# Transformer block: adaptive norms, two attention branches, top-2 mixture of experts

A Trainium2 kernel in Tile, and a series of changes to it. Each change is traced through the code, then its result is given.

The kernel computes one block for 256 tokens of width 1024: adaptive norm, two attention branches, an output projection, a mixture of 32 experts and a final RMS norm. Weights stream through a hand-managed SBUF arena, where `feed` starts the next DMA as soon as a piece is free, and many matmul results go through the four one-bank `wk` slots of `psw`. Experts run in batches of four: one-hot matrices gather up to 32 tokens per expert into `xe`, and `combine` adds the weighted outputs onto the residual rows held in the four PSUM banks of `y`. Assignments beyond 32 per expert are handled by a dynamic loop in `overflow`. Dependencies between tiles are tracked automatically, while marked blocks fix the order of PE and DVE to that of the code.

## The inputs

The reference program's inputs, by name, type and shape:

~~~text
x: float32 [1, 256, 1024]
c: float32 [1, 1024]
w_ada: float32 [1, 1024, 6144]
b_ada: float32 [1, 6144]
norm1_g: float32 [1, 1024]
w_in: float32 [1, 1024, 5120]
lambda_q1: float32 [1, 64]
lambda_k1: float32 [1, 64]
lambda_q2: float32 [1, 64]
lambda_k2: float32 [1, 64]
diff_subln_g: float32 [1, 128]
w_proj_moba: float32 [1, 512, 1024]
w_proj_diff: float32 [1, 512, 1024]
w_out: float32 [1, 1024, 1024]
norm2_g: float32 [1, 1024]
w_group: float32 [1, 1024, 4]
b_group: float32 [1, 4]
w_expert: float32 [1, 1024, 32]
b_expert: float32 [1, 32]
w_gate: float32 [1, 32, 1024, 512]
w_up: float32 [1, 32, 1024, 512]
w_down: float32 [1, 32, 512, 1024]
final_g: float32 [1024]
~~~

## The kernel

This version passes the check below. Parts that the changes do not touch are left out, as marked.

~~~python
from contextlib import ExitStack
import numpy as np
import concourse.bass as bass
import concourse.tile as tile
from concourse import mybir
from concourse.bass import ds
from concourse._compat import with_exitstack
F32 = mybir.dt.float32
F32R = mybir.dt.float32r
BF = mybir.dt.bfloat16
I32 = mybir.dt.int32
U32 = mybir.dt.uint32
AF = mybir.ActivationFunctionType
OP = mybir.AluOpType
AX = mybir.AxisListType
PSUM = bass.MemoryType.PSUM
D = 1024
S = 256
KC = 8
NE = 32
FE = 512
EPS = 1e-6
NEG = -1e30
LAM_INIT = 0.8 - 0.6 * 1.0
SLOT = 8192
NSLOT = 26.75
NOV = 15
OV_AT = NE - 3
FGP = 512
VE_SPLITS = range(0, 12, 2)
ROPE_GP = ()
XTRA = 3
UNITS = ((4, (4,)), (3, (5,)), (5, (8, 9)), (6, (6,)), (7, (7,)), (8, (10,)), (9, (11,)))
DMA_SCRATCH = 1024
PLACES = {"x": 25, "xH": 24, "xL": 23, "xn": 22, "xT": 21, "hT": 20, "wsp0": 14, "cpad": 26,
# ... lines 36 to 41 left out
def constants():
    inv = (np.float32(1.0) / (np.float32(10000.0) ** (np.arange(0, 64, 2, dtype=np.float32) / np.float32(64)))).astype(np.float32)
    ang = np.arange(S, dtype=np.float32)[:, None] * inv[None, :]
    cos = np.cos(ang).astype(np.float32)
    sin = np.sin(ang).astype(np.float32)
    c = np.concatenate([cos, cos, -sin, sin], axis=1)
    return np.ascontiguousarray(c.reshape(2, 128, 2, 64).transpose(1, 0, 2, 3))
class Arena:
    def __init__(self, nc, size):
        self.nc = nc
        self.base = (nc.sbuf_base + 31) // 32 * 32
        nc.alloc_sbuf_tensor("arena", [128, self.base - nc.sbuf_base + size], mybir.dt.uint8)
        self.free = [(0, size)]
        self.n = 0
    def at(self, off, shape, dt, name):
        self.n += 1
        cols = int(np.prod(shape))
        t = self.nc.alloc_sbuf_tensor_at(f"{name}_{self.n}", [128, cols], dt, offset=self.base + off).ap()
        if len(shape) > 1:
            names = "abcde"[:len(shape)]
            t = t.rearrange(f"p ({' '.join(names)}) -> p {' '.join(names)}", **dict(zip(names[1:], shape[1:])))
        return t
# ... lines 64 to 77 left out
    def take(self, off, size):
        (o, n), = [f for f in self.free if f[0] <= off and off + size <= f[0] + f[1]]
        self.free.remove((o, n))
        self.free.extend(f for f in ((o, off - o), (off + size, o + n - off - size)) if f[1])
        self.free.sort()
        return off, size
# ... lines 84 to 94 left out
def tile_block(ctx: ExitStack, tc: tile.TileContext, d, out):
# ... lines 96 to 99 left out
    cp = ctx.enter_context(tc.tile_pool(name="cp", bufs=1))
    small = ctx.enter_context(tc.tile_pool(name="small", bufs=2))
    psw = ctx.enter_context(tc.tile_pool(name="psw", bufs=4, space=PSUM))
    acc_es = ExitStack()
    psa = acc_es.enter_context(tc.tile_pool(name="psa", bufs=4, space=PSUM))
    def wk(name):
        return psw.tile([128, 512], F32, tag="wk", name=name)
    def v3(ap, k):
        return ap.rearrange("p (k n) -> p k n", k=k)
    def kp(ap):
        return ap.rearrange("(k p) n -> p k n", p=128)
    held = {}
    def room(name, size):
        if name not in held:
            held[name] = ar.take(int(PLACES[name] * SLOT), size) if name in PLACES else ar.get(size, True)
            assert held[name] is not None, (name, ar.free)
    def big(name, shape, dt=F32):
        room(name, 4 * int(np.prod(shape)))
        return ar.at(held[name][0], shape, dt, name)
    wanted = []
    def want(name, size):
        wanted.append((name, size))
    def drop(name):
        ar.put(held.pop(name))
    def cut(name, size):
        o, n = held[name]
        held[name] = (o, n - size)
        ar.put((o + n - size, size))
    class Turn:
        def __init__(self, name, size, bufs):
            self.name, self.size, self.bufs, self.i = name, size, bufs, 0
            room(name, size * bufs)
        def new(self, shape, dt=F32, name=None):
            off = held[self.name][0] + self.size * (self.i % self.bufs)
            self.i += 1
            return ar.at(off, shape, dt, name or self.name)
    WIDTHS = (256, 256, 256, 256)
    LAST = tuple((sum(WIDTHS[:i]), w) for i, w in enumerate(WIDTHS))
    order = []
    def both(kind, *units):
        for n in units:
            order.extend((kind, n, h) for h in range(2))
# ... lines 142 to 159 left out
    def feed():
        while wanted:
            name, size = wanted[0]
            r = ar.get(size, True)
            if r is None:
                return
            held[name] = r
            wanted.pop(0)
        while state["i"] < len(order) and (state["i"] == 0 or order[state["i"] - 1] != state["end"]):
            u = order[state["i"]]
            kind, n, h = u
            shape = [4, 512]
            if kind == "gu":
                shape = [2, 2, 512]
            elif kind == "adc":
                shape = [8, 256]
            elif kind == "winq":
                shape = [2, 512]
            elif kind == "dn":
                shape = [2, 1024] if n < NE - 1 else [4, LAST[h][1]]
            r = ar.get(4 * int(np.prod(shape)))
            if r is None:
                return
            t = ar.at(r[0], shape, F32, kind)
            rows, cols = slice(512 * h, 512 * h + 512), slice(512 * n, 512 * n + 512)
            if kind == "gu":
                rows = slice(256 * h, 256 * h + 256)
                sp.dma_start(t[:, 0], kp(d["w_gate"][0, n, rows, :]))
                sp.dma_start(t[:, 1], kp(d["w_up"][0, n, rows, :]))
            elif kind == "adc":
                c = D * n + 256 * h
                sp.dma_start(t, kp(d["w_ada"][0, :, c:c + 256]))
            elif kind == "winq":
                sp.dma_start(t, kp(d["w_in"][0, 256 * h:256 * h + 256, cols]))
            elif kind == "dn" and n < NE - 1:
                sp.dma_start(t, kp(d["w_down"][0, n, 256 * h:256 * h + 256, :]))
            elif kind == "dn":
                c, w = LAST[h]
                sp.dma_start(t, kp(d["w_down"][0, n, :, c:c + w]))
            else:
                src = {"ada": "w_ada", "win": "w_in", "wpm": "w_proj_moba", "wpd": "w_proj_diff", "wo": "w_out"}[kind]
                sp.dma_start(t, kp(d[src][0, rows, cols]))
            held[u] = r
            got[u] = t
            state["i"] += 1
            if extras and state["i"] > XTRA:
                extras.pop(0)()
            if u == state["end"]:
                return
    def upto(u):
        state["end"] = u
        feed()
    def done(u):
        del got[u]
        drop(u)
    crow = cp.tile([KC, 128], F32, name="crow")
    vrow, wrow = big("vrow", [128])[0:R_N], big("wrow", [128])[0:R_M]
    gp.memset(wrow, 0.0)
    def row_load(eng, dst, n):
        eng.dma_start(dst, d[n].rearrange("(k p) -> k p" if n == "final_g" else "o (k p) -> (o k) p", p=128))
# ... lines 220 to 240 left out
    io128 = cp.tile([128, 128], F32, name="io128")
    gp.iota(io128, pattern=[[1, 128]], base=0, channel_multiplier=0, allow_small_or_imprecise_dtypes=True)
    pix = cp.tile([128, 1], F32, name="pix")
    gp.iota(pix, pattern=[[1, 1]], base=0, channel_multiplier=1, allow_small_or_imprecise_dtypes=True)
    ident = cp.tile([128, 128], F32, name="ident")
    ve.tensor_scalar(ident, io128, pix, None, op0=OP.is_equal)
    ones = cp.tile([128, 128], F32, name="ones")
    ve.memset(ones, 1.0)
    nhalf = cp.tile([128, 1], F32, name="nhalf")
    ve.memset(nhalf, -0.5)
    cpad = big("cpad", [KC, 32])
    ccol = cp.tile([128, KC], F32, name="ccol")
    gp.memset(cpad, 0.0)
    oneb = cp.tile([128, 128], BF, name="oneb")
    gp.memset(oneb, 1.0)
    def warm(n, ps):
        for _ in range(n):
            te.matmul(ps, oneb, oneb[:, None, :].to_broadcast([128, 4, 128]), start=True, stop=True,
                      skip_group_check=True)
    def rstd(ss, n, name):
        w = ss.shape[-1]
        m = small.tile([128, 8], F32, tag="r_m", bufs=3, name=name + "m")[:, :w]
        y = small.tile([128, 8], F32, tag="r_y", bufs=4, name=name + "y")[:, :w]
        u = small.tile([128, 8], F32, tag="r_u", bufs=3, name=name + "u")[:, :w]
# ... lines 265 to 274 left out
    vec = cp.tile([128, R_N], F32, name="vec")
    gb1 = cp.tile([128, 2, KC], F32, name="gb1")
    def columns(rows, n, name):
        p = wk(name)
        te.transpose(p[:, :n], rows, ident[:n, :n])
        return p[:, :n]
    def scale_base(i, g, b):
        ve.scalar_tensor_tensor(gb1[:, i, :], vec[:, b:b + 8], 1.0, g, op0=OP.add, op1=OP.mult)
    modT = cp.tile([128, 5, KC], F32, name="modT")
    parts = {}
    turns["part"] = Turn("part", 2048, 2)
    def ada_part(part, w, k0):
        for j in range(w.shape[1]):
            k = k0 + j
            if k == 0:
                ve.tensor_scalar(part, w[:, j, :], ccol[:, k:k + 1], None, op0=OP.mult)
            else:
                ve.scalar_tensor_tensor(part, w[:, j, :], ccol[:, k:k + 1], part, op0=OP.mult, op1=OP.add)
# ... lines 293 to 315 left out
    def ada_ve(u):
        parts[u] = turns["part"].new([512])
        for h in range(2):
            ada_part(parts[u], got[("ada", u, h)], 4 * h)
            done(("ada", u, h))
            feed()
# ... lines 322 to 341 left out
    def rows_of(q, i, k0, n, width=128):
        for k in range(n):
            te.matmul(q[:, 128 * k:128 * k + 128], modT[:, i, k0 + k:k0 + k + 1].to_broadcast([128, width]), ident,
                      start=True, stop=True, skip_group_check=True)
    manual = ExitStack()
    manual.enter_context(tc.manual_schedule(engines={mybir.EngineType.PE}))
    ss1 = cp.tile([128, 2], F32, name="ss1")
    wps = wk("warm")
    warm(12, wps)
    sc.activation(ccol, columns(crow, KC, "crow"), AF.Silu)
    sc.activation(cpad[:, :, 0], ccol, AF.Copy)
    for t in range(2):
        ve.scalar_tensor_tensor(xn[:, t, :], x_sb[:, t, :], 1.0, x_sb[:, t, :], op0=OP.mult, op1=OP.mult,
                                accum_out=ss1[:, t:t + 1])
        rs1 = rstd(ss1[:, t:t + 1], D, f"rs1{t}")
        ve.tensor_scalar(xn[:, t, :], x_sb[:, t, :], rs1, None, op0=OP.mult)
        for g in range(2):
# ... lines 359 to 362 left out
            if g:
                sc.activation(o, v3(p, 4), AF.Copy)
            else:
                ve.tensor_copy(o, v3(p, 4))
    ve.tensor_copy(vec, columns(vrow, R_N, "vec_ps"))
    scale_base(0, vec[:, R_N1:R_N1 + 8], R_B + 8)
    def make_h(k0):
        for k in range(k0, k0 + 2):
            ve.tensor_scalar(hT[:, k, :], xT[:, k, :], modT[:, 0, k:k + 1], modT[:, 1, k:k + 1],
                             op0=OP.mult, op1=OP.add)
            sc.activation(xH[:, k, :], hT[:, k, :], AF.Copy)
            ve.tensor_sub(xL[:, k, :], hT[:, k, :], xH[:, k, :].bitcast(F32))
    nsplit = [0]
    def split(w, k0, n, name):
        t = turns["wsp"].new([2, n, 512], F32R, name)
        wh, wl = t[:, 0], t[:, 1]
        sc.activation(wh, w[:, k0:k0 + n, :], AF.Copy)
        eng = ve if nsplit[0] in VE_SPLITS else gp
        nsplit[0] += 1
        eng.tensor_sub(wl, w[:, k0:k0 + n, :], wh.bitcast(F32))
        return wh, wl
    def piece(acc, chunk, lh, ll, k0, last, ts=(0, 1)):
        wh, wl = chunk
        n = wh.shape[1]
        for k in range(n):
            for t in ts:
                s = slice(128 * t, 128 * t + 128)
                te.matmul(acc[t], lh[:, k0 + k, s], wh[:, k, :], start=k0 + k == 0, stop=False)
                te.matmul(acc[t], ll[:, k0 + k, s], wh[:, k, :], start=False, stop=False)
                te.matmul(acc[t], lh[:, k0 + k, s], wl[:, k, :], start=False, stop=last and k == n - 1)
    def half(acc, u, lh, ll, h, last, tail=False):
        w = got[u]
        chunks = []
        for c in range(4):
            chunks.append(split(w, c, 1, f"{u[0]}{u[1]}{u[2]}{c}"))
            if not tail:
                piece(acc, chunks[c], lh, ll, 4 * h + c, last and c == 3)
        for t in range(2) if tail else ():
            for c in range(4):
                piece(acc, chunks[c], lh, ll, 4 * h + c, last and c == 3, (t,))
        done(u)
        feed()
    def accs(name):
        return [psa.tile([128, 512], F32, tag="acc", name=f"{name}_{t}") for t in range(2)]
    def product(units, lh, ll, name, tail=False):
        acc = accs(name)
        for h, u in enumerate(units):
            last = h == len(units) - 1
            if last and tail:
                turns["wsp"].bufs, turns["wsp"].i = 4, 0
                cut("wsp", held["wsp"][1] - 2 * SLOT)
            half(acc, u, lh, ll, h, last, tail and last)
        return acc
    def in_proj(u):
        return product([("win", u, 0), ("win", u, 1)], xH, xL, f"in{u}")
    ada_first(0)
    ada_first_sum(0)
    acck, accq, accv = accs("ink"), accs("inq"), [wk(f"inv{t}") for t in range(2)]
    warm(4, acck[0])
    make_h(0)
    upto(("winq", 2, 3))
# ... lines 424 to 444 left out
    p_t = Turn("p", 1536, 4)
    pt_t = Turn("pt", 1536, 3)
    omf = big("omf", [4, S])
    upto(None)
    gp.memset(mask[:, 0:128], 0.0)
    ve.tensor_scalar(mask[:, 128:256], io128, pix, -NEG, op0=OP.is_gt, op1=OP.mult)
    def rope(acc, dst, nm, scale=1.0):
        for t in range(2):
            a = rope_t.new([512])
            b = rope_t.new([512])
            src = v3(acc[t], 8)
            bv = v3(b, 8)
            ve.tensor_tensor(v3(a, 8), src, cs[:, t, 0, None, :].to_broadcast([128, 8, 64]), op=OP.mult)
            for i in range(2):
                si = cs[:, t, 1, None, 32 * i:32 * i + 32].to_broadcast([128, 8, 32])
                ve.tensor_tensor(bv[:, :, 32 * i:32 * i + 32], src[:, :, 32 - 32 * i:64 - 32 * i], si, op=OP.mult)
            (gp if nm in ROPE_GP else ve).tensor_tensor(a, a, b, op=OP.add)
            p = wk(f"rt{nm}{t}")
            for c in range(4):
                te.transpose(p[:, 128 * c:128 * c + 128], a[:, 128 * c:128 * c + 128], ident)
            sc.activation(dst[:, :, 128 * t:128 * t + 128], v3(p, 4), AF.Copy, scale=scale)
    rope(acck, qkm[:, 1], "km")
    rope(accq, qkm[:, 0], "qm", -0.125)
    for t in range(2):
        sc.activation(vm[:, t, :], accv[t], AF.Copy)
    wge = cp.tile([128, KC, 40], F32, name="wge")
    bge = cp.tile([1, 40], F32, name="bge")
# ... lines 472 to 476 left out
    wec = cp.tile([128, R_M], F32, name="wec")
    ve.tensor_copy(wec, columns(wrow, R_M, "wec_ps"))
    scale_base(1, wec[:, R_N2:R_N2 + 8], R_B + 32)
    gsub = cp.tile([128, 1], F32, name="gsub")
    ve.tensor_scalar(gsub, wec[:, R_SUB:R_SUB + 1], 1.0 - LAM_INIT, None, op0=OP.mult)
    lpr = cp.tile([64, 2], F32, name="lpr")
    ve.tensor_tensor(lpr, wec[0:64, R_LAM:R_LAM + 4:2], wec[0:64, R_LAM + 1:R_LAM + 4:2], op=OP.mult)
    lam_ps = wk("lam_ps")
    te.matmul(lam_ps[:, 0:2], ones[0:64, :], lpr, start=True, stop=True)
    nlam = cp.tile([128, 4], F32, name="nlam")
    sc.activation(nlam[:, 0:2], lam_ps[:, 0:2], AF.Exp)
# ... lines 488 to 490 left out
    TQ = ((0, slice(0, 128), slice(0, 128)), (1, slice(128, 384), slice(0, 256)))
    def softmax(qk, c, nm):
        s = [wk(f"s{nm}{c}{r}") for r in range(2)]
        for t, cols, keys in TQ:
            for r in range(2):
                rows = slice(64 * r, 64 * r + 64)
                te.matmul(s[r][:, cols], qk[rows, 0, c, 128 * t:128 * t + 128], qk[rows, 1, c, keys],
                          start=True, stop=True)
        res = []
        for r in range(2):
            p = p_t.new([384])
            m = small.tile([128, 4], F32, tag="sm", bufs=6, name=f"m{nm}{c}{r}")
            for t, cols, keys in TQ:
                ve.tensor_tensor_reduce(p[:, cols], s[r][:, cols], mask[:, 128 - 128 * t:], 1.0, 3e38, op0=OP.add, op1=OP.min,
                                        accum_out=m[:, t:t + 1])
                sc.activation(p[:, cols], p[:, cols], AF.Exp, bias=m[:, t:t + 1], scale=-1.0,
                              accum_out=m[:, 2 + t:3 + t])
            ve.reciprocal(m[:, 2:4], m[:, 2:4])
            res.append((p, m))
        return res
    def transpose_p(p, nm):
        q = wk(f"pt{nm}")
        for i in range(3):
            te.transpose(q[:, 128 * i:128 * i + 128], p[:, 128 * i:128 * i + 128], ident)
        pt = pt_t.new([384])
        sc.activation(pt, q[:, 0:384], AF.Copy)
        return pt
    for c in range(4):
        pts = []
# ... lines 520 to 531 left out
    def adas(u):
        for a in dict(UNITS)[u]:
            ada_ve(a)
            ada_sum(a)
# ... lines 536 to 546 left out
    for h in range(4):
        (p1, m1), (p2, m2) = softmax(qkd, h, "d")
        ve.tensor_scalar(m2[:, 2:4], m2[:, 2:4], nlam, None, op0=OP.mult)
        for t, cols, keys in TQ:
            ve.tensor_scalar(p1[:, cols], p1[:, cols], m1[:, 2 + t:3 + t], None, op0=OP.mult)
            ve.scalar_tensor_tensor(p1[:, cols], p2[:, cols], m2[:, 2 + t:3 + t], p1[:, cols], op0=OP.mult, op1=OP.add)
        pt = transpose_p(p1, f"d{h}")
        vs = slice(128 * h, 128 * h + 128)
        te.matmul(od[0][:, vs], pt[:, 0:128], vd_[:, 0, vs], start=True, stop=True)
        te.matmul(od[1][:, vs], pt[:, 128:256], vd_[:, 0, vs], start=True, stop=False)
        te.matmul(od[1][:, vs], pt[:, 256:384], vd_[:, 1, vs], start=False, stop=True)
    for n in ("wrow", "brow", "cs", "mask", "p", "pt"):
        drop(n)
    sig = [big("sig0", [2, D])]
    feed()
    def gate(u):
        acc = in_proj(u)
        i, n = (u - 6) // 2, (u - 6) % 2
        for t in range(2):
            sc.activation(sig[i][:, t, 512 * n:512 * n + 512], acc[t], AF.Sigmoid)
    gate(6)
    adas(6)
    sd = small.tile([128, 8], F32, tag="sd", name="sd")
    for t in range(2):
        for h in range(4):
            vs = slice(128 * h, 128 * h + 128)
            sc.activation(ods[:, t, vs], od[t][:, vs], AF.Square, accum_out=sd[:, 4 * t + h:4 * t + h + 1])
    rsd = rstd(sd, 128, "rsd")
    omd = ar.at(held["qk"][0], [2, 4, S], F32R, "omd")
    for t in range(2):
# ... lines 577 to 582 left out
        ts = slice(128 * t, 128 * t + 128)
        sc.activation(omd[:, 0, :, ts], v3(p, 4), AF.Copy, scale=gsub)
        ve.scalar_tensor_tensor(omd[:, 1, :, ts], v3(p, 4), gsub, omd[:, 0, :, ts].bitcast(F32),
                                op0=OP.mult, op1=OP.subtract)
    for n in ("part", "v", "rope"):
# ... lines 588 to 603 left out
    for n in range(2):
# ... lines 605 to 607 left out
        for t in range(2):
# ... lines 609 to 615 left out
            ts = slice(128 * t, 128 * t + 128)
            sc.activation(mH[:, 4 * n:4 * n + 4, ts], v3(p, 4), AF.Copy)
            ve.tensor_sub(mL[:, 4 * n:4 * n + 4, ts], v3(p, 4), mH[:, 4 * n:4 * n + 4, ts].bitcast(F32))
    for n in ("sig0", "sig1", "omf", "omh", "qk"):
        drop(n)
# ... lines 621 to 623 left out
    iom = cp.tile([128, NE], F32, name="iom")
    gp.iota(iom, pattern=[[1, NE]], base=0, channel_multiplier=0, allow_small_or_imprecise_dtypes=True)
    gof = cp.tile([128, 4, 8], F32, name="gof")
    gp.iota(gof, pattern=[[1, 4], [0, 8]], base=0, channel_multiplier=0, allow_small_or_imprecise_dtypes=True)
    slots = cp.tile([128, 4, 32], F32, name="slots")
    gp.iota(slots, pattern=[[512, 4], [1, 32]], base=0, channel_multiplier=0, allow_small_or_imprecise_dtypes=True)
    slots = slots.rearrange("p a b -> p (a b)")
    e512 = cp.tile([1, NE], BF, name="e512")
    ve.tensor_scalar(e512, iom[0:1, :], 512.0, None, op0=OP.mult)
    trib = cp.tile([128, 128], BF, name="trib")
# ... lines 634 to 638 left out
    for k in range(KC):
        ve.tensor_scalar(wge[:, k, :], wge[:, k, :], modT[:, 2, k:k + 1], None, op0=OP.mult)
    te.matmul(cb_ps[:, 64:104], ones[0:1, :], bge, start=True, stop=True)
    cb = cp.tile([128, 40], F32, name="cb")
    ve.tensor_copy(cb, cb_ps[:, 64:104])
    def rt(shape, name, dt=F32):
        return cp.tile([128] + shape, dt, name=name, bufs=1)
    ss2, ms2, m2 = rt([2, 2], "ss2"), rt([2], "ms2"), rt([2], "m2")
    lp = [wk(f"lg{t}") for t in range(2)]
    for n in range(2):
        acc = product([("wo", n, 0), ("wo", n, 1)], mH, mL, f"wo{n}", tail=n == 1)
        cols = slice(512 * n, 512 * n + 512)
        for t in range(2):
# ... lines 652 to 655 left out
            for i in range(4):
                te.transpose(p[:, 128 * i:128 * i + 128], x_sb[:, t, 512 * n + 128 * i:512 * n + 128 * i + 128], ident)
            sc.activation(acc[t], x_sb[:, t, cols], AF.Square, accum_out=ss2[:, t, n:n + 1])
            if (n, t) == (1, 1):
                ve.tensor_copy(x2T[:, :, ts], v3(p, 4))
            else:
                sc.activation(x2T[:, :, ts], v3(p, 4), AF.Copy)
            for k in range(4 * n, 4 * n + 4):
                te.matmul(lp[t][:, 0:40], x2T[:, k - 4 * n, ts], wge[:, k, :], start=k == 0, stop=k == KC - 1)
# ... lines 665 to 680 left out
    for t in range(2):
# ... lines 682 to 702 left out
        ve.scalar_tensor_tensor(mt[:, t, :], iom, idx[:, t, 1:2], oh, op0=OP.is_equal, op1=OP.add)
        te.matmul(pos[:, t, :], oneb[0:1, :], e512, start=True, stop=False)
        if t == 1:
            te.matmul(pos[:, t, :], oneb, mt[:, 0, :], start=False, stop=False)
        te.matmul(pos[:, t, :], trib, mt[:, t, :], start=False, stop=True)
        for i in range(2):
            ve.scalar_tensor_tensor(pj, iom, idx[:, t, i:i + 1], pos[:, t, :],
                                    op0=OP.is_equal, op1=OP.mult, accum_out=ms[:, t, i:i + 1])
    psy = ctx.enter_context(tc.tile_pool(name="psy", bufs=1, space=PSUM, reuse_waits="tile"))
    y = psy.tile([128, 2, D], F32, name="y")
    class Batch:
        def __init__(self, base, piece, mb=None, width=128):
            self.base, self.width = base, width
            o = held[piece][0]
            for n, shape in (("t1", [2, width]), ("pr", [2, width]), ("tw", [2, width]), ("xe", [KC, width])):
                setattr(self, n, ar.at(o, shape, F32, n))
                o += 4 * int(np.prod(shape))
            self.outs = piece + "o"
            self.ready = 0
            self.mb = ms if mb is None else mb
            if base and mb is None:
                self.mb = small.tile([128, 2, 2], F32, tag="mb", name=f"mb{base}")
                ve.tensor_scalar(self.mb, ms, -16.0 * base, None, op0=OP.add)
        def out_piece(self):
            o = held[self.outs][0]
            self.pt, self.dq = ar.at(o, [S], F32, "pt"), ar.at(o + 4 * S, [D], F32, "dq")
        def one_hots(self, s):
            for t in range(2):
                ve.tensor_scalar(self.t1[:, t, s], slots[:, s], self.mb[:, t, 0:1], None, op0=OP.is_equal)
                ve.scalar_tensor_tensor(self.pr[:, t, s], slots[:, s], self.mb[:, t, 1:2], self.t1[:, t, s],
                                        op0=OP.is_equal, op1=OP.add)
                ve.tensor_scalar(self.pr[:, t, s], self.pr[:, t, s], rs2[:, t, :], None, op0=OP.mult)
        def gather(self, s):
            w = s.stop - s.start
            if self.ready < s.stop:
                self.one_hots(s)
            for g in range(2):
                p = wk(f"xe{self.base}{s.start}{g}")
                for i in range(4):
                    k = 4 * g + i
                    for t in range(2):
                        te.matmul(p[:, w * i:w * i + w], x_sb[:, t, 128 * k:128 * k + 128], self.pr[:, t, s],
                                  start=t == 0, stop=t == 1)
                for i in range(4):
                    k = 4 * g + i
                    ve.tensor_scalar(self.xe[:, k, s], p[:, w * i:w * i + w], modT[:, 2, k:k + 1], modT[:, 3, k:k + 1],
                                     op0=OP.mult, op1=OP.add)
        def gather_first(self):
            s = slice(0, 32)
            self.one_hots(s)
            self.ready = s.stop
            p = wk(f"xr{self.base}")
            for t in range(2):
                for j in range(4):
                    te.matmul(p[32 * j:32 * j + 32, 0:256], self.pr[:, t, s], x_sb[:, t, 256 * j:256 * j + 256],
                              start=t == 0, stop=t == 1)
            r = self.tw.rearrange("p t n -> p (t n)")
            sc.activation(r, p[:, 0:256], AF.Copy)
            q = wk(f"xs{self.base}")
            wps = wk("wps")
            warm(2, wps)
            for h in range(2):
                te.transpose(q[:, 128 * h:128 * h + 128], r[:, 128 * h:128 * h + 128], ident)
            src = q[:, 0:256].rearrange("p (h j s) -> p h j s", h=2, j=4)
            xe = self.xe[:, :, s].rearrange("p (j h) s -> p h j s", h=2)
            sc2, sh2 = (modT[:, i, :].rearrange("p (j h) -> p h j", h=2)[:, :, :, None].to_broadcast([128, 2, 4, 32])
                        for i in (2, 3))
            ve.tensor_tensor(xe, src, sc2, op=OP.mult)
            ve.tensor_tensor(xe, xe, sh2, op=OP.add)
            warm(2, wps)
            self.one_hots(slice(32, 128))
            self.ready = 128
        def weights(self):
            w = self.width
            for t in range(2):
                ve.tensor_scalar(self.tw[:, t, :], slots[:, 0:w], self.mb[:, t, 1:2], wts[:, t, 1:2], op0=OP.is_equal,
                                 op1=OP.mult)
                ve.scalar_tensor_tensor(self.tw[:, t, :], self.t1[:, t, :], wts[:, t, 0:1], self.tw[:, t, :],
                                        op0=OP.mult, op1=OP.add)
            p = wk(f"pt{self.base}")
            for t in range(2):
                te.transpose(p[0:w, 128 * t:128 * t + 128], self.tw[:, t, :], ident)
            sc.activation(self.pt[0:w, :], p[0:w, 0:256], AF.Copy)
        def combine(self, rows, last=False):
            for t in range(2):
                for n in range(2):
                    te.matmul(y[:, t, 512 * n:512 * n + 512], self.pt[rows, 128 * t:128 * t + 128],
                              self.dq[rows, 512 * n:512 * n + 512], start=False, stop=last, skip_group_check=True)
    BATCH, OUTS = 7 * 1024, 5 * 1024
    want("batch0", BATCH)
    feed()
    cur = Batch(0, "batch0")
    hid_t = Turn("hid", 512, 2)
    hq_t = Turn("hq", 512, 2)
    feed()
    g2g = [None]
    def swiglu(gu, nm):
        hid = hid_t.new([128])
        sc.activation(hid, gu[:, 0:128], AF.Silu)
        ve.tensor_tensor(hid, hid, gu[:, 128:256], op=OP.mult)
        tp = wk(f"tp{nm}")
        te.transpose(tp[:, 0:128], hid, ident)
        hq = hq_t.new([128])
        sc.activation(hq, tp[:, 0:128], AF.Copy)
        return hq
    def up(gu, xe, w, first, last):
        for j in range(4):
            te.matmul(gu[32 * j:32 * j + 32, 0:256], xe, w[:, :, 128 * j:128 * j + 128], start=first, stop=last)
    def down(dn, hq, w, k):
        for j in range(4):
            te.matmul(dn[32 * j:32 * j + 32, 0:256], hq[:, 32 * k:32 * k + 32], w[:, 256 * j:256 * j + 256],
                      start=k == 0, stop=k == 3)
    def scale_g2(dq, s, dn):
        for j in range(4):
            r = slice(32 * j, 32 * j + 32)
            ve.tensor_tensor(dq[s, 256 * j:256 * j + 256], dn[r, 0:256], g2g[0][r, :], op=OP.mult)
    def hidden(e, b):
        s = slice(32 * (e % 4), 32 * (e % 4) + 32)
        gu = wk(f"gu{e}")
        for q in range(4):
# ... lines 823 to 827 left out
            if e == NE - 1:
                warm(3, y[:, 0, 0:512])
        return swiglu(gu, e)
    def outputs(e, b, hq):
        if e == 0:
            g2g[0] = big("g2g", [256])
            q = wk("g2g")
            for j in range(4):
                rows_of(q[32 * j:32 * j + 32], 4, 2 * j, 2, 32)
            ve.tensor_copy(g2g[0], q[:, 0:256])
        dn = wk(f"dn{e}")
        for i in range(2):
            w = got[("dn", e, i)]
            if (e, i) == (0, 0):
                want(b.outs, OUTS)
            for k in range(2):
                down(dn, hq, w[:, k, :], 2 * i + k)
            done(("dn", e, i))
            feed()
            if e == NE - 2:
                warm((4, 2)[i], y[:, 0, 0:512])
        if e == 0:
            b.out_piece()
        scale_g2(b.dq, slice(32 * (e % 4), 32 * (e % 4) + 32), dn)
    def last_outputs(hq, b):
        e = NE - 1
        tail = len(LAST) - 1
        m3, ss3 = rt([2], "m3"), rt([2, tail + 2], "ss3")
        ve.memset(ss3[:, :, tail + 1], EPS * D)
        with tc.manual_schedule(engines={mybir.EngineType.PE, mybir.EngineType.DVE, mybir.EngineType.Activation}):
            def first(i):
                c, n = LAST[i]
                n //= 4
                dn = wk(f"dn{e}{i}")
                w = got[("dn", e, i)]
                for k in range(4):
                    for j in range(4):
                        te.matmul(dn[32 * j:32 * j + 32, 0:n], hq[:, 32 * k:32 * k + 32], w[:, k, n * j:n * j + n],
                                  start=k == 0, stop=k == 3)
                for j in range(4):
                    r = slice(32 * j, 32 * j + 32)
                    ve.tensor_tensor(b.dq[96:128, c + n * j:c + n * j + n], dn[r, 0:n], g2p[r, c // 4:c // 4 + n],
                                     op=OP.mult)
            first(0)
            for i, (c, n) in enumerate(LAST):
                cols = slice(c, c + n)
                if i < tail:
                    first(i + 1)
                if i == 0:
                    warm(0, y[:, 0, 0:512])
                z = [wk(f"z{i}{t}") for t in range(2 if i == tail else 1)]
                zs = [z[t % len(z)][:, n * t:n * t + n] for t in range(2)]
                for t in range(2):
                    te.matmul(zs[t], b.pt[:, 128 * t:128 * t + 128], b.dq[:, cols], start=True, stop=True)
                if i < tail:
                    ve.tensor_tensor(fo[:, :, cols], v3(z[0][:, 0:2 * n], 2), ysb[:, :, cols], op=OP.add)
                for t in range(2):
                    if i == tail:
                        ve.tensor_tensor(fo[:, t, cols], zs[t], ysb[:, t, cols], op=OP.add)
                    if (i, t) == (tail, 1):
                        ve.scalar_tensor_tensor(junk2[:, 0:n], fo[:, t, cols], 1.0, fo[:, t, cols], op0=OP.mult,
                                                op1=OP.mult, accum_out=ss3[:, t, i:i + 1])
                    else:
                        sc.activation(junk[:, 0:n], fo[:, t, cols], AF.Square, accum_out=ss3[:, t, i:i + 1])
                if c < FGP:
                    gp.tensor_tensor(fo[:, :, cols], fo[:, :, cols], fg[:, None, cols].to_broadcast([128, 2, n]),
                                     op=OP.mult)
            ve.tensor_reduce(m3, ss3, axis=AX.X, op=OP.add)
            q3, u3, r3 = rt([2], "q3"), rt([2], "u3"), rt([2], "r3")
            gp.tensor_tensor(q3, m3, nhalf.to_broadcast([128, 2]), op=OP.pow)
            for t in range(2):
                ve.scalar_tensor_tensor(u3[:, t:t + 1], q3[:, t:t + 1], m3[:, t:t + 1], q3[:, t:t + 1], op0=OP.mult,
                                        op1=OP.mult)
            for t in range(2):
                ve.scalar_tensor_tensor(r3[:, t:t + 1], u3[:, t:t + 1], -3.0, q3[:, t:t + 1], op0=OP.add, op1=OP.mult)
            for t in range(2):
                r, rows = r3[:, t:t + 1], slice(128 * t, 128 * t + 128)
                sc.activation(fo[:, t, 0:FGP], fo[:, t, 0:FGP], AF.Copy, scale=r)
                ve.scalar_tensor_tensor(fo[:, t, FGP:D], fo[:, t, FGP:D], r, fg[:, FGP:D], op0=OP.mult, op1=OP.mult)
                for cols in (slice(0, FGP), slice(FGP, D)):
                    sp.dma_start(out[0, rows, cols], fo[:, t, cols])
    def first_rows():
        for t in range(2):
            for n in range(2):
                te.matmul(y[:, t, 512 * n:512 * n + 512], ident, x_sb[:, t, 512 * n:512 * n + 512],
                          start=True, stop=False, skip_group_check=True)
    wts = rt([2, 2], "wts")
    gw = rt([2, 1], "gw")
    nmx = rt([2, 1], "nmx")
    def pick_weights():
        ve.tensor_scalar(nmx, g8[:, :, 0:1], -1.0, None, op0=OP.mult)
        for t in range(2):
            sc.activation(rt([4], f"gx{t}"), lg[:, t, 0:4], AF.Exp, bias=nmx[:, t, :], accum_out=gw[:, t, :])
        ve.tensor_tensor(wts[:, :, 1:2], v8[:, :, 1:2], v8[:, :, 0:1], op=OP.subtract)
        sc.activation(wts[:, :, 1:2], wts[:, :, 1:2], AF.Exp)
        ve.scalar_tensor_tensor(wts[:, :, 0:1], wts[:, :, 1:2], 1.0, gw, op0=OP.add, op1=OP.mult)
        ve.reciprocal(wts[:, :, 0:1], wts[:, :, 0:1])
        ve.tensor_tensor(wts[:, :, 1:2], wts[:, :, 1:2], wts[:, :, 0:1], op=OP.mult)
    mo = rt([2, 2], "mo")
    tbi = rt([NOV + 1], "tbi", I32)
    def overflow_rows():
        le = big("le", [NOV * NE + 8 * NE])
        o, le = le[:, NOV * NE:], le[:, 0:NOV * NE].rearrange("p (a b) -> p a b", a=NOV)
        cnt, nch, inc, exc, *oj = (o[:, NE * i:NE * i + NE] for i in range(8))
        cnt_ps = wk("cnt_ps")
        for t in range(2):
            te.matmul(cnt_ps[:, 0:NE], oneb, mt[:, t, :], start=t == 0, stop=t == 1)
        ve.tensor_copy(cnt, cnt_ps[:, 0:NE])
        ve.tensor_scalar(nch, cnt, 32.0, None, op0=OP.is_gt)
        for j in range(2, 8):
            ve.scalar_tensor_tensor(nch, cnt, 32.0 * j, nch, op0=OP.is_gt, op1=OP.add)
        ve.tensor_tensor_scan(inc, ones[:, 0:NE], nch, 0.0, op0=OP.mult, op1=OP.add)
        ve.tensor_tensor(exc, inc, nch, op=OP.subtract)
        tbf = rt([NOV + 1], "tbf")
        ve.tensor_tensor(le[0:1], inc[0:1, None, :].to_broadcast([1, NOV, NE]),
                         io128[0:1, 0:NOV, None].to_broadcast([1, NOV, NE]), op=OP.is_le)
        ve.tensor_reduce(tbf[0:1, 0:NOV], le[0:1], axis=AX.X, op=OP.add)
        ve.tensor_scalar(tbf[0:1, 0:NOV], tbf[0:1, 0:NOV], NE - 1.0, None, op0=OP.min)
        ve.tensor_copy(tbf[0:1, NOV:NOV + 1], inc[0:1, NE - 1:NE])
        ve.tensor_copy(tbi[0:1], tbf[0:1])
        ob = rt([2, 2], "ob")
        for t in range(2):
            for i in range(2):
                ve.scalar_tensor_tensor(oj[2 * t + i], iom, idx[:, t, i:i + 1], exc, op0=OP.is_equal,
                                        op1=OP.mult, accum_out=ob[:, t, i:i + 1])
        po, vd = rt([2, 2], "po"), rt([2, 2], "vd")
        ve.scalar_tensor_tensor(po, idx, -512.0, ms, op0=OP.mult, op1=OP.add)
        ve.scalar_tensor_tensor(mo, ob, 32.0, po, op0=OP.mult, op1=OP.add)
        ve.tensor_scalar(vd, po, 32.0, None, op0=OP.is_ge)
        ve.scalar_tensor_tensor(mo, mo, -31.0, vd, op0=OP.add, op1=OP.mult)
        ve.tensor_scalar(mo, mo, -1.0, None, op0=OP.add)
        drop("le")
    def overflow():
        assert state["i"] == len(order)
        wb = big("wb", [2, 1024])
        b = Batch("ov", "ov", mo, 32)
        b.out_piece()
        n = nc.values_load(tbi[0:1, NOV:NOV + 1], min_val=0, max_val=NOV)
        with tc.If(n > 0):
            with tc.For_i(0, n) as i:
                e = sp.value_load(tbi[0:1, ds(i, 1)], min_val=0, max_val=NE - 1)
                b.gather(slice(0, 32))
# ... lines 970 to 972 left out
                for k in range(KC):
                    w = v3(wb[:, k % 2, :], 2)
                    rows = slice(128 * k, 128 * k + 128)
                    sp.dma_start(w[:, 0, :], d["w_gate"][0, ds(e, 1), rows, :].rearrange("o p n -> (o p) n"))
                    sp.dma_start(w[:, 1, :], d["w_up"][0, ds(e, 1), rows, :].rearrange("o p n -> (o p) n"))
                    up(gu, b.xe[:, k, :], w, k == 0, k == KC - 1)
                hq = swiglu(gu, "o")
                dn = wk("odn")
                for k in range(4):
                    w = wb[:, k % 2, :]
                    sp.dma_start(w, d["w_down"][0, ds(e, 1), 128 * k:128 * k + 128, :].rearrange("o p n -> (o p) n"))
                    down(dn, hq, w, k)
                scale_g2(b.dq, slice(0, 32), dn)
                b.combine(slice(0, 32))
        drop("ov")
        drop("ovo")
        drop("wb")
        feed()
    first_rows()
    with tc.manual_schedule(engines={mybir.EngineType.PE, mybir.EngineType.DVE}):
        cur.gather_first()
        pick_weights()
        overflow_rows()
    nxt = None
    for e in range(NE):
        if e % 4 == 0 and e >= 4:
            cur.out_piece()
        if e == OV_AT - 2:
            want("wb", SLOT)
            want("ov", 2 * 1024)
            want("ovo", OUTS)
        hq = hidden(e, cur)
        if e == NE - 2:
            with tc.manual_schedule(engines={mybir.EngineType.PE}):
                hq, hl = hidden(NE - 1, cur), hq
                warm(3, y[:, 0, 0:512])
                outputs(e, cur, hl)
                last_outputs(hq, cur)
            break
        outputs(e, cur, hq)
        if e == 0:
            cur.gather(slice(32, 128))
        if e % 4 == 0:
            cur.weights()
        if e == 1:
            want("batch1", BATCH)
            want("batch1o", OUTS)
        if e % 4 == 2 and e + 4 < NE:
            nxt = Batch(32 * (e + 2), f"batch{(e + 2) // 4 % 2}")
            nxt.gather(slice(0, 128))
        if e == NE - 6:
            for n, k in (("tail", 4096 + 2048 + 1024), ("fo", SLOT)):
                want(n, k)
        if e == NE - 4:
            o = held["tail"][0]
            fg, junk, junk2, g2p = (ar.at(o + i, [n], F32, "tail")
                                    for i, n in ((0, D), (4096, 256), (5120, 256), (6144, 256)))
            fo = big("fo", [2, D])
            for n in range(2):
                q = wk(f"fg{n}")
                for k in range(4):
                    te.matmul(q[:, 128 * k:128 * k + 128],
                              wec[:, R_F + 4 * n + k:R_F + 4 * n + k + 1].to_broadcast([128, 128]), ident,
                              start=True, stop=True, skip_group_check=True)
                ve.tensor_scalar(fg[:, 512 * n:512 * n + 512], q, -16.0, None, op0=OP.mult)
            q = wk("g2p")
            for c, n in LAST:
                n //= 4
                for j in range(4):
                    k, i = divmod(c + n * j, 128)
                    te.matmul(q[32 * j:32 * j + 32, c // 4:c // 4 + n], modT[:, 4, k:k + 1].to_broadcast([128, 32]),
                              ident[:, i:i + n], start=True, stop=True, skip_group_check=True)
            ve.tensor_copy(g2p, q[:, 0:256])
        if e == OV_AT:
            overflow()
            ysb = ar.at(held["x"][0], [2, D], F32, "ysb")
            for t in range(2):
                sc.activation(ysb[:, t, :], y[:, t, :], AF.Copy)
        if e % 4 == 3:
            cur.combine(slice(0, 128), e == NE - 5)
            cur = nxt
_INS = ['x', 'c', 'w_ada', 'b_ada', 'norm1_g', 'w_in', 'lambda_q1', 'lambda_k1', 'lambda_q2', 'lambda_k2',
        'diff_subln_g', 'w_proj_moba', 'w_proj_diff', 'w_out', 'norm2_g', 'w_group', 'b_group', 'w_expert',
        'b_expert', 'w_gate', 'w_up', 'w_down', 'final_g']
def kernel(**inputs):
# ... lines 1058 to 1061 left out
    for name in _INS + ["consts"]:
        a = np.ascontiguousarray(inputs[name]) if name != "consts" else constants()
        arrays[f"in_{name}_dram"] = a
        aps[name] = nc.dram_tensor(f"in_{name}_dram", a.shape, mybir.dt.from_np(a.dtype), kind="ExternalInput").ap()
    o = nc.dram_tensor("out_0_dram", (1, S, D), F32, kind="ExternalOutput").ap()
    with tile.TileContext(nc) as tc:
        tile_block(tc, aps, o)
    r = _run(nc, [arrays], core_ids=[0])
    return r.results[0]["out_0_dram"]
~~~

## The check

Each version is built for the chip and then run in the instruction-level simulator with its race detector on. The run must end, and the outputs must be finite and agree with the reference within bounds. A version can fail by a data race (a PSUM bank conflict among them), a semaphore race, a deadlock, NaN or inf, wrong values, a read of memory that it has not written, or a refusal by the build. The simulator fills memory that was never written with NaN and refuses most reads of bytes that still belong to an earlier tile. Tile gives a tile its slot at its first write; tiles of one tag take their slots in the order in which the code first writes them, while other ready work may be reordered; a deadlock over slots is found when the kernel is built.

## Change 1, to the kernel above

This one passes the check and is taken as given; a later change starts from it.

~~~diff
--- before.py
+++ after.py
@@ -734,8 +734,7 @@
                 ve.tensor_scalar(self.pr[:, t, s], self.pr[:, t, s], rs2[:, t, :], None, op0=OP.mult)
         def gather(self, s):
             w = s.stop - s.start
-            if self.ready < s.stop:
-                self.one_hots(s)
+            self.one_hots(s)
             for g in range(2):
                 p = wk(f"xe{self.base}{s.start}{g}")
                 for i in range(4):
@@ -750,7 +749,6 @@
         def gather_first(self):
             s = slice(0, 32)
             self.one_hots(s)
-            self.ready = s.stop
             p = wk(f"xr{self.base}")
             for t in range(2):
                 for j in range(4):
@@ -759,8 +757,6 @@
             r = self.tw.rearrange("p t n -> p (t n)")
             sc.activation(r, p[:, 0:256], AF.Copy)
             q = wk(f"xs{self.base}")
-            wps = wk("wps")
-            warm(2, wps)
             for h in range(2):
                 te.transpose(q[:, 128 * h:128 * h + 128], r[:, 128 * h:128 * h + 128], ident)
             src = q[:, 0:256].rearrange("p (h j s) -> p h j s", h=2, j=4)
@@ -769,9 +765,6 @@
                         for i in (2, 3))
             ve.tensor_tensor(xe, src, sc2, op=OP.mult)
             ve.tensor_tensor(xe, xe, sh2, op=OP.add)
-            warm(2, wps)
-            self.one_hots(slice(32, 128))
-            self.ready = 128
         def weights(self):
             w = self.width
             for t in range(2):
@@ -795,6 +788,7 @@
     hid_t = Turn("hid", 512, 2)
     hq_t = Turn("hq", 512, 2)
     feed()
+    cur.gather_first()
     g2g = [None]
     def swiglu(gu, nm):
         hid = hid_t.new([128])
@@ -875,20 +869,16 @@
                     first(i + 1)
                 if i == 0:
                     warm(0, y[:, 0, 0:512])
-                z = [wk(f"z{i}{t}") for t in range(2 if i == tail else 1)]
-                zs = [z[t % len(z)][:, n * t:n * t + n] for t in range(2)]
+                z = wk(f"z{i}")
                 for t in range(2):
-                    te.matmul(zs[t], b.pt[:, 128 * t:128 * t + 128], b.dq[:, cols], start=True, stop=True)
-                if i < tail:
-                    ve.tensor_tensor(fo[:, :, cols], v3(z[0][:, 0:2 * n], 2), ysb[:, :, cols], op=OP.add)
-                for t in range(2):
-                    if i == tail:
-                        ve.tensor_tensor(fo[:, t, cols], zs[t], ysb[:, t, cols], op=OP.add)
-                    if (i, t) == (tail, 1):
-                        ve.scalar_tensor_tensor(junk2[:, 0:n], fo[:, t, cols], 1.0, fo[:, t, cols], op0=OP.mult,
-                                                op1=OP.mult, accum_out=ss3[:, t, i:i + 1])
-                    else:
-                        sc.activation(junk[:, 0:n], fo[:, t, cols], AF.Square, accum_out=ss3[:, t, i:i + 1])
+                    te.matmul(z[:, n * t:n * t + n], b.pt[:, 128 * t:128 * t + 128], b.dq[:, cols], start=True, stop=True)
+                ve.tensor_tensor(fo[:, :, cols], v3(z[:, 0:2 * n], 2), ysb[:, :, cols], op=OP.add)
+                sc.activation(junk[:, 0:n], fo[:, 0, cols], AF.Square, accum_out=ss3[:, 0, i:i + 1])
+                if i < tail - 1:
+                    sc.activation(junk[:, 0:n], fo[:, 1, cols], AF.Square, accum_out=ss3[:, 1, i:i + 1])
+                else:
+                    ve.scalar_tensor_tensor(junk2[:, 0:n], fo[:, 1, cols], 1.0, fo[:, 1, cols], op0=OP.mult,
+                                            op1=OP.mult, accum_out=ss3[:, 1, i:i + 1])
                 if c < FGP:
                     gp.tensor_tensor(fo[:, :, cols], fo[:, :, cols], fg[:, None, cols].to_broadcast([128, 2, n]),
                                      op=OP.mult)
@@ -988,11 +978,6 @@
         drop("ovo")
         drop("wb")
         feed()
-    first_rows()
-    with tc.manual_schedule(engines={mybir.EngineType.PE, mybir.EngineType.DVE}):
-        cur.gather_first()
-        pick_weights()
-        overflow_rows()
     nxt = None
     for e in range(NE):
         if e % 4 == 0 and e >= 4:
@@ -1012,6 +997,9 @@
         outputs(e, cur, hq)
         if e == 0:
             cur.gather(slice(32, 128))
+            first_rows()
+            pick_weights()
+            overflow_rows()
         if e % 4 == 0:
             cur.weights()
         if e == 1:
~~~

## Change 2, to the kernel above

~~~diff
--- before.py
+++ after.py
@@ -988,7 +988,6 @@
         drop("ovo")
         drop("wb")
         feed()
-    first_rows()
     with tc.manual_schedule(engines={mybir.EngineType.PE, mybir.EngineType.DVE}):
         cur.gather_first()
         pick_weights()
~~~

The change deletes the call of `first_rows` that stood before the manually scheduled block. Two things are to be checked: whether the `x_sb` rows still reach `y` before `ysb` is copied from it, and whether the first `combine`, which issues its matmuls with `start=False`, meets data and written-bits in `y` that this kernel has set.

`first_rows` issues four matmuls of `ident` against `x_sb` with `start=True`, one per 512-column half of each `t`, and so fills `y` with the residual rows. At expert 29 `sc.activation(ysb[:, t, :], y[:, t, :], AF.Copy)` carries `y` towards the output. Without the call the residual is missing, a fault of values that shows only after expert 29.

`y` takes 2 x 1024 x 4 = 8192 bytes per partition, four banks. `psw` keeps four of the eight, so `y` takes over the four of `psa`, where the `wo1` accumulators lay. Their matmuls set the written-bits of all 512 columns. The Trainium skill, "PSUM — Partial Sum Buffer", states that ScalarE and VectorE writes leave the bits alone and that a matmul without `first_mm` adds where they are set.

The first matmuls on `y` are now those of `cur.combine(slice(0, 128), e == NE - 5)` at `e` = 3, with `start=False`. They read bytes that still belong to the `wo1` accumulators, 26 experts before the copy. A chip would add the stale numbers too.

Verdict: it reads memory that it has not written, or goes out of bounds.

Result: the version read memory that it had not written, or went out of bounds.

~~~text
RuntimeError: Attempt to read data for psum tensor y_2310 (id: 114) accessed memory that's potentially conflicting with
  - wo1_0_2138 (line 406, id: 109)
~~~

## Change 3, on top of change 1

~~~diff
--- before.py
+++ after.py
@@ -749,6 +749,7 @@
         def gather_first(self):
             s = slice(0, 32)
             self.one_hots(s)
+            self.ready = s.stop
             p = wk(f"xr{self.base}")
             for t in range(2):
                 for j in range(4):
@@ -757,6 +758,8 @@
             r = self.tw.rearrange("p t n -> p (t n)")
             sc.activation(r, p[:, 0:256], AF.Copy)
             q = wk(f"xs{self.base}")
+            wps = wk("wps")
+            warm(2, wps)
             for h in range(2):
                 te.transpose(q[:, 128 * h:128 * h + 128], r[:, 128 * h:128 * h + 128], ident)
             src = q[:, 0:256].rearrange("p (h j s) -> p h j s", h=2, j=4)
@@ -765,6 +768,9 @@
                         for i in (2, 3))
             ve.tensor_tensor(xe, src, sc2, op=OP.mult)
             ve.tensor_tensor(xe, xe, sh2, op=OP.add)
+            warm(2, wps)
+            self.one_hots(slice(32, 128))
+            self.ready = 128
         def weights(self):
             w = self.width
             for t in range(2):
@@ -788,7 +794,6 @@
     hid_t = Turn("hid", 512, 2)
     hq_t = Turn("hq", 512, 2)
     feed()
-    cur.gather_first()
     g2g = [None]
     def swiglu(gu, nm):
         hid = hid_t.new([128])
@@ -978,6 +983,11 @@
         drop("ovo")
         drop("wb")
         feed()
+    first_rows()
+    with tc.manual_schedule(engines={mybir.EngineType.PE, mybir.EngineType.DVE}):
+        cur.gather_first()
+        pick_weights()
+        overflow_rows()
     nxt = None
     for e in range(NE):
         if e % 4 == 0 and e >= 4:
@@ -997,9 +1007,6 @@
         outputs(e, cur, hq)
         if e == 0:
             cur.gather(slice(32, 128))
-            first_rows()
-            pick_weights()
-            overflow_rows()
         if e % 4 == 0:
             cur.weights()
         if e == 1:
~~~

The change puts the warm-ups and the early one-hots back into `gather_first` and returns it, with `first_rows`, `pick_weights` and `overflow_rows`, to the place before the expert loop. Two things are to be checked: whether the fixed PE and DVE order lets `p`, `wps`, `q` and `cnt_ps` obtain `psw` slots, and whether `gather` rewrites columns 32 to 128 of `t1` and `pr` with unchanged values.

`psw` has four slots. The PE first writes `p` (eight matmuls), then `wps`, then `q` (two transposes), and in `overflow_rows` `cnt_ps`. ACT reads `p` in `sc.activation(r, p[:, 0:256], AF.Copy)`, and the transposes need that `r`. `wps` has no reader, so only its own four matmuls keep its slot, and they precede `cnt_ps` on the PE. DVE reads `q` in `ve.tensor_tensor(xe, src, sc2, op=OP.mult)`, ahead of `ve.tensor_copy(cnt, cnt_ps[:, 0:NE])`. Each wait for a slot points to an earlier line, so no circle closes.

`gather(slice(32, 128))` runs `one_hots` on those columns a second time. Its first instruction overwrites `t1`, its second overwrites `pr` from `slots`, `self.mb` and `t1`, and only then is `pr` multiplied in place by `rs2`, so that factor enters once.

`self.mb` is `ms`, which `overflow_rows` only reads, into `po`. The matmuls of `gather_first` use columns 0 to 32 of `pr`. The rewrite therefore yields the same numbers, ahead of the matmuls in `gather` that read them.

Verdict: it passes the check.

Result: the version passed the check.

## Change 4, on top of change 3

~~~diff
--- before.py
+++ after.py
@@ -734,7 +734,8 @@
                 ve.tensor_scalar(self.pr[:, t, s], self.pr[:, t, s], rs2[:, t, :], None, op0=OP.mult)
         def gather(self, s):
             w = s.stop - s.start
-            self.one_hots(s)
+            if self.ready < s.stop:
+                self.one_hots(s)
             for g in range(2):
                 p = wk(f"xe{self.base}{s.start}{g}")
                 for i in range(4):
~~~

The change makes `gather` call `one_hots` only when `ready` lies below the end of the requested slice. Two things are to be checked: whether `gather_first` has written all of columns 32 to 128 of `pr` and `t1` by the time `ready` says 128, and whether every later `Batch`, the `ov` one included, enters `gather` with a `ready` that still triggers `one_hots`.

`one_hots(s)` writes columns `s` of `t1` and `pr` for both `t`. `gather_first` calls it with `slice(0, 32)`, sets `ready` to 32, calls it with `slice(32, 128)` and then sets `ready` to 128. The flag is a Python attribute read while the kernel is built, so 128 means that the writes of all 128 columns stand earlier in the code. At expert 0 `cur.gather(slice(32, 128))` finds 128 < 128 false. Its matmuls read `self.pr[:, t, s]`, and the tracked read-after-write dependency holds them behind the DVE writes; `weights` reads all of `t1` in the same way.

Every other `Batch` starts with `self.ready = 0`. Those made at `e % 4 == 2 and e + 4 < NE`, seven of them from `e` = 2 to 26, call `nxt.gather(slice(0, 128))`: 0 < 128, so all columns are built.

The `ov` batch has `width` 32 and calls `b.gather(slice(0, 32))`: 0 < 32. The call stands inside `tc.For_i(0, n)`, whose body is traced once, so its `one_hots` instructions run on every trip.

Verdict: it passes the check.

Result: the version passed the check.

## Change 5, to the kernel above

~~~diff
--- before.py
+++ after.py
@@ -769,7 +769,7 @@
                         for i in (2, 3))
             ve.tensor_tensor(xe, src, sc2, op=OP.mult)
             ve.tensor_tensor(xe, xe, sh2, op=OP.add)
-            warm(2, wps)
+            warm(3, y[:, 0, 0:512])
             self.one_hots(slice(32, 128))
             self.ready = 128
         def weights(self):
~~~

The change points the second warm-up in `gather_first` at `y[:, 0, 0:512]` with three matmuls, where it made two into `wps`. Two things are to be checked: whether `wps`, now last written before the transposes into `q`, frees its `psw` slot for later `wk` tiles, and whether `y[:, 0, 0:512]` holds the rows from `first_rows` when `combine` accumulates onto it.

`warm(2, wps)` writes `wps` ahead of the two transposes into `q`. The release of a tile waits for all its accessors, and for `wps` those are now these two matmuls. Its slot is free again before `cnt_ps` is first written, so the four slots of `psw` still serve the later `wk` tiles.

`first_rows()` stands before the block and puts the `x_sb` rows into all four 512-column pieces of `y`. `warm(3, y[:, 0, 0:512])` comes later in the code on one of those pieces, so the write-after-write dependency keeps it behind; the Trainium skill, "TensorE: Matmul & The Clock Gate", also has MATMULs complete in program order. Each of its matmuls has `start=True` and multiplies `oneb` by itself over 128 rows, so each overwrites every element with 128.0.

From expert 3 on `combine` adds with `start=False` onto 128.0 where the residual of tokens 0 to 127, columns 0 to 511, should stand. At expert 29 `ysb` takes this over, `fo` adds it, and the row sums in `ss3` include it. The output rows of those tokens are wrong.

Verdict: it gives wrong values.

Result: the version gave wrong values.

~~~text
output 0 (1, 256, 1024): relative error 9.734e-01 (under 2e-2 is asked for); farthest at (0, 126, 249): 5.909581184387207 for -68.10811614990234
~~~

## Change 6, on top of change 3

~~~diff
--- before.py
+++ after.py
@@ -734,7 +734,8 @@
                 ve.tensor_scalar(self.pr[:, t, s], self.pr[:, t, s], rs2[:, t, :], None, op0=OP.mult)
         def gather(self, s):
             w = s.stop - s.start
-            self.one_hots(s)
+            if self.ready < s.stop:
+                self.one_hots(s)
             for g in range(2):
                 p = wk(f"xe{self.base}{s.start}{g}")
                 for i in range(4):
@@ -758,8 +759,7 @@
             r = self.tw.rearrange("p t n -> p (t n)")
             sc.activation(r, p[:, 0:256], AF.Copy)
             q = wk(f"xs{self.base}")
-            wps = wk("wps")
-            warm(2, wps)
+            warm(3, y[:, 0, 0:512])
             for h in range(2):
                 te.transpose(q[:, 128 * h:128 * h + 128], r[:, 128 * h:128 * h + 128], ident)
             src = q[:, 0:256].rearrange("p (h j s) -> p h j s", h=2, j=4)
@@ -768,7 +768,7 @@
                         for i in (2, 3))
             ve.tensor_tensor(xe, src, sc2, op=OP.mult)
             ve.tensor_tensor(xe, xe, sh2, op=OP.add)
-            warm(2, wps)
+            warm(3, y[:, 0, 0:512])
             self.one_hots(slice(32, 128))
             self.ready = 128
         def weights(self):
@@ -983,7 +983,6 @@
         drop("ovo")
         drop("wb")
         feed()
-    first_rows()
     with tc.manual_schedule(engines={mybir.EngineType.PE, mybir.EngineType.DVE}):
         cur.gather_first()
         pick_weights()
@@ -1007,7 +1006,8 @@
         outputs(e, cur, hq)
         if e == 0:
             cur.gather(slice(32, 128))
-        if e % 4 == 0:
+            first_rows()
+        if e % 4 == 0 and e:
             cur.weights()
         if e == 1:
             want("batch1", BATCH)
~~~

The change restores the `ready` guard, aims both warm-ups in `gather_first` at `y`, moves `first_rows` after expert 0's `gather`, and calls `weights` only for nonzero multiples of four. Two things are to be checked: whether `first_rows` overwrites all that the warm-ups leave in `y` before any `combine`, and whether the first batch's `pt` is written before its `combine` reads it.

Both warm-ups write only `y[:, 0, 0:512]`, three matmuls each with `start=True`. `first_rows` now follows `cur.gather(slice(32, 128))` at expert 0 and covers both `t` and both 512-column halves with `start=True`, so it overwrites that piece and fills the other three. It comes later in the code on the same bytes, and the first `combine` stands at `e` = 3. `x_sb` is intact until `ysb` replaces it at expert 29. This place holds.

The first batch gets its `pt` in `outputs`, where `e == 0` calls `b.out_piece()`. For `pt` that only names 1024 bytes of the arena through `ar.at`; it writes nothing. The write is `sc.activation(self.pt[0:w, :], p[0:w, 0:256], AF.Copy)` in `weights`.

With `if e % 4 == 0 and e:` the call falls away at `e` = 0 and comes first at `e` = 4, when `cur` is already the second batch. At `e` = 3 `combine` uses `self.pt[rows, 128 * t:128 * t + 128]` as its stationary operand, in bytes still holding what an earlier arena tenant left. A chip would take those bytes as routing weights.

Verdict: it reads memory that it has not written, or goes out of bounds.

Result: the version read memory that it had not written, or went out of bounds.

~~~text
RuntimeError: Attempt to read data for sbuf tensor pt_280_2490 (id: 370) accessed memory that's potentially conflicting with
  - dn_206_1714 (line 59, id: 256)
~~~

## Change 7, to the kernel above

~~~diff
--- before.py
+++ after.py
@@ -769,9 +769,6 @@
                         for i in (2, 3))
             ve.tensor_tensor(xe, src, sc2, op=OP.mult)
             ve.tensor_tensor(xe, xe, sh2, op=OP.add)
-            warm(2, wps)
-            self.one_hots(slice(32, 128))
-            self.ready = 128
         def weights(self):
             w = self.width
             for t in range(2):
~~~

The change removes from the end of `gather_first` the second warm-up, the one-hots for columns 32 to 128 and the assignment of 128 to `ready`. Two things are to be checked: whether the remaining value of `ready` makes `gather` write those columns of `pr` and `t1` before they are read, and whether `wps`, with one `warm` left, releases its `psw` slot to later tiles.

`self.ready = s.stop` leaves `ready` at 32, after `one_hots` has written columns 0 to 32 of `t1` and `pr`. The matmuls of `gather_first` read `pr` in those 32 columns only, and `hidden(0, cur)` works on `s` = 0 to 32. At expert 0 `cur.gather(slice(32, 128))` finds 32 < 128 and calls `one_hots` for the other 96 columns ahead of its own matmuls on `self.pr[:, t, s]`; the tracked read-after-write dependency holds the PE behind the DVE.

`cur.weights()` is called after that and reads `self.t1[:, t, :]`: columns 0 to 32 come from `gather_first`, 32 to 128 from `gather`. `hidden(1, cur)`, on columns 32 to 64, is traced after both.

`wps` is written by the two matmuls of the remaining `warm(2, wps)`, before the transposes into `q`, and has no reader. A tile is released when its accessors are done, so these two matmuls suffice. In the block the first writes are `p`, `wps`, `q` and `cnt_ps`: four tiles for the four slots of `psw`, and `wps` is finished before `cnt_ps` is written.

Verdict: it passes the check.

Result: the version passed the check.
